# A change to a kernel

A Trainium2 kernel in raw Bass. Each change is traced through the code before it is run; then its result is given, and at the end why.

## The inputs

From the reference program:

~~~python
D_MODEL = 2048
BATCH = 1
SEQ = 512
DEPTH = 1
DEC_BATCH = 8
DEC_SEQ = 1
PAST_LEN = 4096
PAGE_SIZE = 128
N_GROUPS = 4
G_WIDTH = D_MODEL // N_GROUPS
A_CONV = 3
RET_HEADS = 4
RET_DK = G_WIDTH // RET_HEADS
RET_DV = G_WIDTH // RET_HEADS
RET_CHUNK = 128
ROPE_BASE = 10000.0
RWKV_HEAD = 64
RWKV_HEADS = G_WIDTH // RWKV_HEAD
W_LORA = 64
A_LORA = 64
G_LORA = 128
SHIFT_W = 3 * G_WIDTH + W_LORA + A_LORA + G_LORA
RWKV_GN_EPS = 64e-5
D_CONV = 31
N_MEM = 256
XA_HEADS = 4
XA_HD = D_MODEL // XA_HEADS
D_FF = 4 * D_MODEL
A_COLS = 3 * G_WIDTH
B_COLS = 4 * G_WIDTH
C_COLS = SHIFT_W
D_COLS = 2 * G_WIDTH
P_IN = A_COLS + B_COLS + C_COLS + D_COLS
EPS = 1e-6
kernel_name = 'hybrid_parallel_groups_decoder_step'
~~~

The reference program's inputs, by name, type and shape:

~~~text
x_prompt: float32 [1, 512, 2048]
x_sample: float32 [8, 1, 2048]
mem_prompt: float32 [1, 256, 2048]
state_conv_a: float32 [1, 8, 2, 512]
state_ret: float32 [1, 8, 4, 128, 128]
state_shift: float32 [1, 8, 1792]
state_wkv: float32 [1, 8, 8, 64, 64]
state_conv_d: float32 [1, 8, 30, 512]
cache_mem_k: float32 [1, 8, 256, 4, 512]
cache_mem_v: float32 [1, 8, 256, 4, 512]
g_mix: float32 [1, 2048]
w_in: float32 [1, 2048, 6400]
conv_a_w: float32 [1, 3, 512]
mu_c: float32 [1, 1792]
w0: float32 [1, 512]
w2: float32 [1, 64, 512]
a0: float32 [1, 512]
a2: float32 [1, 64, 512]
g2: float32 [1, 128, 512]
k_k: float32 [1, 512]
k_a: float32 [1, 512]
r_k: float32 [1, 512]
lnx_g: float32 [1, 512]
lnx_b: float32 [1, 512]
conv_d_w: float32 [1, 31, 512]
conv_d_b: float32 [1, 512]
ln_d_g: float32 [1, 512]
ln_d_b: float32 [1, 512]
w_out: float32 [1, 2048, 2048]
g_xa: float32 [1, 2048]
g_mem: float32 [1, 2048]
wq_x: float32 [1, 2048, 2048]
wk_x: float32 [1, 2048, 2048]
wv_x: float32 [1, 2048, 2048]
wo_x: float32 [1, 2048, 2048]
g_mlp: float32 [1, 2048]
w_up: float32 [1, 2048, 8192]
w_down: float32 [1, 8192, 2048]
g_final: float32 [2048]
~~~

## The kernel

This version passes the check below. Parts that the changes do not touch are left out, as marked.

~~~python
from contextlib import ExitStack
import numpy as np
import concourse.bass as bass
from concourse import mybir
F32 = mybir.dt.float32
F32R = mybir.dt.float32r
ACT = mybir.ActivationFunctionType
ALU = mybir.AluOpType
AX = mybir.AxisListType.X
P = 128
DM = 2048
KT = DM // P
NP = 512
NS = 8
T = NP + NS
H2 = T // 2
NM = 256
G = 512
GT = G // P
UK = 8
RING = 4
NA_T, NB_T, NC_T, ND_T = 12, 16, 14, 8
IN_T = NA_T + NB_T + NC_T + ND_T
C0, B0, D0, A0 = 0, NC_T, NC_T + NB_T, NC_T + NB_T + ND_T
FB = 8
FT = 4 * DM // P // FB
U_KV = 0
U_IN = U_KV + 2 * 2 * KT
U_OUT = U_IN + 2 * IN_T
U_Q = U_OUT + 2 * KT
U_O = U_Q + 2 * KT
U_MLP = U_O + 2 * KT
UNITS = U_MLP + FB * (2 * FT + KT)
CH = 64
LEVELS = 6
RC = 128
TAPS = 31
RWKV_EPS = 64e-5
EPS = 1e-6
PRM = {}
# ... lines 41 to 46 left out
PRM_W = _col
def constants():
# ... lines 49 to 54 left out
    blk = np.zeros((P, P), f)
# ... lines 56 to 72 left out
    same = blk > 0
    c["m_lt"] = (same & (s[:, None] < s[None, :])).astype(f)
    c["m_le"] = (s[:, None] <= t[None, :]).astype(f)
    lv = []
    for l in range(LEVELS):
        b = 1 << l
        lv.append((same & ((s[None, :] // b) % 2 == 1) & (s[:, None] // b == s[None, :] // b - 1)).astype(f))
# ... lines 80 to 90 left out
CST = {}
# ... lines 92 to 95 left out
CST_W = _col
W_COLS = 38400
OFF_X = 2 * KT * T
OFF_RSTD = OFF_X + KT * T
OFF_ACC = OFF_RSTD + T
OFF_SQ = OFF_ACC + T
OFF_STG = OFF_SQ + 2 * T
OFF_MISC = OFF_STG + 2 * T
OFF_Y = W_COLS - KT * T
XA_SCALE = float(512) ** -0.5
LD_SCALE = -float(np.exp(-0.5))
class Lane:
    def __init__(self, eng, sem):
        self.eng, self.sem, self.n, self.base = eng, sem, 0, 0
    def done(self, ins):
        self.n += 1
        ins.then_inc(self.sem, 1)
        self.eng.wait_ge(self.sem, self.base + self.n)
    def tell(self, ins, sem, value):
        ins.then_inc(sem, 1)
        self.eng.wait_ge(sem, value)
def program(nc, A, O):
    ctx = ExitStack()
    with ctx:
        sems = {}
        def S(name):
            if name not in sems:
                sems[name] = ctx.enter_context(nc.semaphore(name))
            return sems[name]
        def at(kind, name):
            parts = ("mem", "x", "o", "m", "f") if kind in ("sq", "acc") else ("mem", "x", "y", "o", "a", "m")
            return parts.index(name) * (KT + (kind == "acc"))
        def sb(name, shape, dt=F32):
            return ctx.enter_context(nc.sbuf_tensor(name, shape, dt))
# ... lines 130 to 133 left out
        ident, ones, swap, blk, eye2 = (sb(n, [P, CST[n][1]]) for n in ("ident", "ones", "swap", "blk", "eye2"))
        m_lt, m_le, m_lv, notfirst, epst = (sb(n, [P, CST[n][1]]) for n in ("m_lt", "m_le", "m_lv", "notfirst", "eps"))
        with nc.sbuf_tensor("work", [P, W_COLS], F32) as work:
# ... lines 137 to 140 left out
        with nc.sbuf_tensor("uh", [P, FT, T], F32R) as uh, nc.sbuf_tensor("ul", [P, FT, T], F32R) as ul:
# ... lines 142 to 144 left out
        sb("after", [P, 2 * FT * T - 2 * KT * NM])
        gp = ctx.enter_context(nc.psum_tensor("gp", [P, 2, 2, 512], F32))
        mp = ctx.enter_context(nc.psum_tensor("mp", [P, 4, 512], F32))
        pt = nc.dram_tensor("proj_scratch", [P, IN_T, T], F32, kind="Internal").ap()
        vt = nc.dram_tensor("v_scratch", [P, 2, DM], F32, kind="Internal").ap()
        xt = nc.dram_tensor("x_scratch", [P, KT, T], F32, kind="Internal").ap()
        def wk(off, *dims):
            n = int(np.prod(dims))
            v = work[:, off:off + n]
            if len(dims) == 2:
                v = v.rearrange("p (a b) -> p a b", a=dims[0])
            if len(dims) == 3:
                v = v.rearrange("p (a b c) -> p a b c", a=dims[0], b=dims[1])
            if len(dims) == 4:
                v = v.rearrange("p (a b c d) -> p a b c d", a=dims[0], b=dims[1], c=dims[2])
            return v
        def pr(name, j):
            c = PRM[name][0] + j
            return prm[:, c:c + 1]
        X = wk(OFF_X, KT, T)
# ... lines 165 to 170 left out
        Y = wk(OFF_Y, KT, T)
        def halves(ap):
            return ap.rearrange("p (h t) -> p h t", h=2)
        def tile(ap, n):
            if isinstance(n, int):
                return ap[:, n, :]
            return ap[:, bass.ds(n, 1), :].rearrange("p a t -> p (a t)")
        def gphalf(par):
            return gp[:, par, :, 0:H2]
# ... lines 180 to 182 left out
        NORMS = {"d": 0, "b": 1, "c": 2}
        PER_NORM = {"src": (1, 1, 1), "mean": (1, GT, GT), "var": (1, GT, GT), "std": (1, GT, GT), "xc": (GT, GT, GT), "sq": (GT, GT, GT)}
        def base(tag, what):
            return sum(PER_NORM[what][:NORMS[tag]])
        def norm_pe(pe, tag, lhsT, src, sqt, joint):
            pe.wait_ge(S("norm_src"), base(tag, "src") + 1)
            mean, var = (0, "norm_mean", src), (2, "norm_var", sqt)
            steps = [(j, *x) for x in (mean, var) for j in range(GT)] if joint else [(j, *x) for j in range(GT) for x in (mean, var)]
            for j, bank, sem, m in steps:
                if bank == 0 and not joint and j:
                    pe.wait_ge(S("norm_xc"), base(tag, "xc") + j)
                if bank == 2:
                    pe.wait_ge(S("norm_sq"), base(tag, "sq") + j + 1)
                    if not joint and j:
                        pe.wait_ge(S("norm_std"), base(tag, "std") + j)
                for h, (c0, c1) in enumerate(two_halves):
                    last = nc.tensor.matmul(mp[:, bank + h, 0:H2], lhsT[:, :], m[:, j, c0:c1],
                                            start=(j == 0 or not joint), stop=(j == GT - 1 or not joint))
                if not joint or j == GT - 1:
                    last.then_inc(S(sem), 1)
        def norm_act(act, tag, src, sqt, n, eps, joint):
            for j in range(GT):
                act.wait_ge(S("norm_xc"), base(tag, "xc") + j + 1)
                nc.scalar.activation(sqt[:, j, :], src[:, j, :], ACT.Square).then_inc(S("norm_sq"), 1)
                if not joint:
                    act.wait_ge(S("norm_var"), base(tag, "var") + j + 1)
                    nc.scalar.activation(halves(sqt[:, j, :]), mp[:, 2:4, 0:H2], ACT.Sqrt, scale=1.0 / n,
                                         bias=epst[:, eps:eps + 1]).then_inc(S("norm_std"), 1)
            if joint:
                act.wait_ge(S("norm_var"), base(tag, "var") + 1)
                nc.scalar.activation(halves(sqt[:, 0, :]), mp[:, 2:4, 0:H2], ACT.Sqrt, scale=1.0 / n,
                                     bias=epst[:, eps:eps + 1]).then_inc(S("norm_std"), 1)
        def norm_dve(dve, lane, tag, src, sqt, n, joint):
            for j in range(GT):
                dve.wait_ge(S("norm_mean"), base(tag, "mean") + (1 if joint else j + 1))
                nc.vector.scalar_tensor_tensor(out=halves(src[:, j, :]), in0=mp[:, 0:2, 0:H2], scalar=-1.0 / n,
                                               in1=halves(src[:, j, :]), op0=ALU.mult, op1=ALU.add).then_inc(S("norm_xc"), 1)
                if not joint:
                    dve.wait_ge(S("norm_std"), base(tag, "std") + j + 1)
                    lane.done(nc.vector.reciprocal(sqt[:, j, :], sqt[:, j, :]))
                    dve.wait_ge(S("norm_xc"), base(tag, "xc") + j + 1)
                    lane.done(nc.vector.tensor_tensor(src[:, j, :], src[:, j, :], sqt[:, j, :], ALU.mult))
            if joint:
                dve.wait_ge(S("norm_std"), base(tag, "std") + 1)
                dve.wait_ge(S("norm_xc"), base(tag, "xc") + GT)
                lane.done(nc.vector.reciprocal(sqt[:, 0, :], sqt[:, 0, :]))
                for j in range(GT):
                    lane.done(nc.vector.tensor_tensor(src[:, j, :], src[:, j, :], sqt[:, 0, :], ALU.mult))
# ... lines 231 to 236 left out
        def d_pe(pe):
            norm_pe(pe, "d", ones, d_c, d_t, True)
# ... lines 239 to 331 left out
        def bank(n, *dims):
            v = mp[:, n, 0:int(np.prod(dims))]
            return v.rearrange("p (a b) -> p a b", a=dims[0]) if len(dims) == 2 else v
        def b_act(act, lane):
            for s_ in ("a_done", "d_done"):
                act.wait_ge(S(s_), 1)
            act.wait_ge(S("mix_stored"), 16 * (1 + GT + 2))
            act.dma_start(b_in, pt[:, B0:B0 + NB_T, :]).then_inc(S("b_loaded"), 16)
            for n, t in (("cos", b_cos), ("sin", b_sin), ("dmat", wk(9360, 512)), ("qdec", wk(9872, 512)),
                         ("kdec", wk(10384, 512)), ("sel", wk(10896, 1024))):
                c, w = CST[n]
                act.dma_start(t, A["consts"][:, c:c + w]).then_inc(S("b_loaded"), 16)
            act.wait_ge(S("b_rotated"), 1)
            act.dma_start(b_st, A["st_ret"]).then_inc(S("b_st_loaded"), 16)
            act.wait_ge(S("b_st_loaded"), 16)
            for h in range(GT):
                nc.scalar.activation(b_st[:, :, h, :], b_st[:, :, h, :], ACT.Copy, scale=gam[h]).then_inc(S("b_st_dec"), 1)
            act.wait_ge(S("b_s_final"), 1)
            act.dma_start(O["ret_p"], b_s).then_inc(S("mix_stored"), 16)
            act.wait_ge(S("b_st_new"), NS * GT)
            act.dma_start(O["ret_s"], b_st).then_inc(S("mix_stored"), 16)
            norm_act(act, "b", b_o, b_t, RC, 0, False)
            act.wait_ge(S("b_normed"), 1)
            nc.scalar.activation(b_t, b_g, ACT.Sigmoid).then_inc(S("b_sig"), 1)
# ... lines 356 to 468 left out
        c_r, c_k, c_v = c_xs[:, 0:GT, :], c_xs[:, GT:2 * GT, :], c_xs[:, 2 * GT:3 * GT, :]
        c_a = wk(14560, GT, T)
        c_exc = wk(16640, GT, T)
        c_kk = wk(18720, GT, T)
        c_inc = wk(20800, GT, T)
        c_t = wk(22880, GT, T)
        c_o = wk(24960, GT, T)
# ... lines 476 to 481 left out
        x_kk, x_b, x_k, x_v, x_bc, x_kc = (wk(512 * n, GT, P) for n in range(6))
        n_b, n_k, n_v, n_kk = (wk(3072 + 512 * n, GT, P) for n in range(4))
        x_A, x_B = wk(5120, GT, P), wk(5632, GT, P)
        x_RB, x_RK, r_d, r_e = (wk(6144 + 256 * n, GT, CH) for n in range(4))
        c_S = wk(13520, GT, P)
        g_in, g_ex = wk(14032, GT, CH), wk(14288, GT, CH)
        x_Al, x_M, x_W, x_Y = (wk(22880 + 512 * n, GT, P) for n in range(4))
        x_MT, x_F, x_H = (wk(28072 + 512 * n, GT, P) for n in range(3))
        g_iv = wk(29608, GT, CH)
        n_tk, n_ty = n_kk, x_Y
        def over(t, n, w):
            return t.unsqueeze(1).broadcast_to([P, n, w])
        def c_act(act, lane):
            act.wait_ge(S("b_done"), 1)
            act.wait_ge(S("mix_stored"), 16 * (1 + GT + 2 + 2))
            act.dma_start(cx_in, pt[:, C0:C0 + NC_T, :]).then_inc(S("c_loaded"), 16)
            for t, n in ((c_sh, "st_shift"), (c_wa, "lora_wa"), (c_g2, "lora_g2")):
                act.dma_start(t, A[n]).then_inc(S("c_loaded"), 16)
            act.wait_ge(S("c_loaded"), 64)
            act.dma_start(O["shift"], cx_in[:, :, NP - 1:]).then_inc(S("mix_stored"), 16)
            act.wait_ge(S("c_shifted"), NC_T)
            nc.scalar.activation(c_xs[0:64, 12, :], c_xs[0:64, 12, :], ACT.Tanh).then_inc(S("c_act0"), 1)
            nc.scalar.activation(c_sg, c_xs[:, 13, :], ACT.Sigmoid).then_inc(S("c_act0"), 1)
            for n in range(GT):
                act.wait_ge(S("c_lora"), n + 1)
                nc.scalar.activation(halves(c_exc[:, n, :]), mp[:, 0:2, 0:H2], ACT.Sigmoid, bias=pr("w0", n)).then_inc(S("c_wa"), 1)
                nc.scalar.activation(halves(c_a[:, n, :]), mp[:, 2:4, 0:H2], ACT.Sigmoid, bias=pr("a0", n)).then_inc(S("c_wa"), 1)
            for n in range(GT):
                act.wait_ge(S("c_kk2"), n + 1)
                nc.scalar.activation(halves(c_t[:, n, :]), mp[:, (n % 2) * 2:(n % 2) * 2 + 2, 0:H2], ACT.Sqrt).then_inc(S("c_kkn"), 1)
            act.wait_ge(S("mix_stored"), 16 * (1 + GT + 2 + 2 + 1))
            act.wait_ge(S("c_vectors"), 1)
            act.dma_start(cs_S, A["st_wkv"]).then_inc(S("c_st_loaded"), 16)
            nc.scalar.activation(c_exc[:, :, NP:], c_exc[:, :, NP:], ACT.Exp).then_inc(S("c_sw"), 1)
            act.wait_ge(S("c_s_new"), 1)
            act.dma_start(O["wkv_s"], cs_S).then_inc(S("mix_stored"), 16)
            act.wait_ge(S("mix_stored"), 16 * (1 + GT + 2 + 2 + 1 + 1))
            lane.tell(nc.scalar.activation(g_in[:, 0, 0:1], epst[:, 0:1], ACT.Copy), S("c_area"), 1)
            for i in range(0, NP // CH):
                ts = bass.ds(i * CH, CH)
                act.wait_ge(S("c_state"), i + 1)
                nc.scalar.activation(g_in, c_inc[:, :, ts], ACT.Exp).then_inc(S("c_g"), 1)
                nc.scalar.activation(g_iv, c_inc[:, :, ts], ACT.Exp, scale=-1.0).then_inc(S("c_g"), 1)
                nc.scalar.activation(g_ex, c_exc[:, :, ts], ACT.Exp).then_inc(S("c_g"), 1)
                act.wait_ge(S("c_tr"), i * 4 + 1)
                nc.scalar.activation(n_b, bank(0, GT, P), ACT.Copy).then_inc(S("c_na"), 1)
                act.wait_ge(S("c_tr"), i * 4 + 3)
                nc.scalar.activation(n_v, bank(2, GT, P), ACT.Copy).then_inc(S("c_na"), 1)
                act.wait_ge(S("c_Y"), i + 1)
                nc.scalar.activation(x_Y, bank(3, GT, P), ACT.Copy).then_inc(S("c_Yc"), 1)
                for l in range(1, LEVELS):
                    act.wait_ge(S("c_W"), i * (LEVELS - 1) + l)
                    nc.scalar.activation(x_W, bank(0, GT, P), ACT.Copy).then_inc(S("c_Wc"), 1)
                act.wait_ge(S("c_T"), i * 2 + 2)
                nc.scalar.activation(n_ty, bank(0, GT, P), ACT.Copy, scale=-1.0).then_inc(S("c_Tc"), 1)
                act.wait_ge(S("c_H"), i + 1)
                nc.scalar.activation(x_H, bank(3, GT, P), ACT.Copy).then_inc(S("c_Hc"), 1)
            act.wait_ge(S("c_state"), NP // CH + 1)
            act.dma_start(O["wkv_p"], c_S).then_inc(S("mix_stored"), 16)
            norm_act(act, "c", c_o, c_t, 64, 1, False)
        def c_pe(pe):
# ... lines 543 to 564 left out
            for i in range(0, NP // CH):
                def four(bk, pairs, w=P):
                    for p in range(GT):
                        for q, (a, b) in enumerate(pairs):
                            last = nc.tensor.matmul(mp[:, bk, p * w:(p + 1) * w], a(p), b(p), start=(q == 0), stop=(q == len(pairs) - 1))
                    return last
                def of(t):
                    return lambda p: t[:, p, :]
                pe.wait_ge(S("c_x"), i * 11 + 11)
                for n, x in enumerate((x_bc, x_kc, x_v, x_kk)):
                    for p in range(GT):
                        last = nc.tensor.transpose(mp[:, n, p * P:(p + 1) * P], x[:, p, :], ident[:, :])
                    last.then_inc(S("c_tr"), 1)
                pe.wait_ge(S("c_na"), i * 2 + 2)
                pe.wait_ge(S("c_nd"), i * 2 + 2)
                four(0, [(of(x_b), of(x_kk))]).then_inc(S("c_P"), 1)
                four(1, [(of(x_k), of(x_kk))]).then_inc(S("c_P"), 1)
                four(2, [(of(x_b), of(r_d))], CH).then_inc(S("c_P"), 1)
                four(3, [(of(x_k), of(r_d))], CH).then_inc(S("c_P"), 1)
                pe.wait_ge(S("c_A0"), i + 1)
                for p in range(GT):
                    last = nc.tensor.transpose(mp[:, 0, p * P:(p + 1) * P], x_Al[:, p, :], ident[:, :])
                last.then_inc(S("c_W0"), 1)
                pe.wait_ge(S("c_Pm"), i * 4 + 4)
                four(3, [(of(x_B), of(n_v))]).then_inc(S("c_Y"), 1)
                for l in range(1, LEVELS):
                    pe.wait_ge(S("c_Al"), i * (LEVELS - 1) + l)
                    pe.wait_ge(S("c_M"), i * (2 * LEVELS - 1) + 2 * l)
                    four(0, [(of(x_Al), of(x_M))]).then_inc(S("c_W"), 1)
                    pe.wait_ge(S("c_Wc"), i * (LEVELS - 1) + l)
                    if l < LEVELS - 1:
                        four(1, [(of(x_MT), of(x_W))]).then_inc(S("c_Z"), 1)
                    four(2, [(of(x_W), of(x_MT))]).then_inc(S("c_Z"), 1)
                pe.wait_ge(S("c_M"), i * (2 * LEVELS - 1) + (2 * LEVELS - 1))
                pe.wait_ge(S("c_Yc"), i + 1)
                four(0, [(of(x_MT), of(x_Y))]).then_inc(S("c_T"), 1)
                four(1, [(of(x_MT), of(n_kk))]).then_inc(S("c_T"), 1)
                pe.wait_ge(S("c_Tc"), i + 1)
                pe.wait_ge(S("c_Tk"), i + 1)
                four(2, [(of(n_tk), of(n_b))]).then_inc(S("c_F"), 1)
                four(3, [(of(n_k), of(n_v)), (of(n_b), of(n_ty))]).then_inc(S("c_H"), 1)
                four(0, [(of(n_tk), of(x_RB))], CH).then_inc(S("c_R"), 1)
                pe.wait_ge(S("c_Re"), i + 1)
                four(1, [(of(n_v), of(x_RK)), (of(n_ty), of(x_RB)), (of(c_S), of(r_e))], CH).then_inc(S("c_out"), 1)
                pe.wait_ge(S("c_Fc"), i * GT + GT)
                four(2, [(of(x_F), of(c_S))]).then_inc(S("c_new"), 1)
# ... lines 611 to 618 left out
            for n in range(GT):
                pe.wait_ge(S("c_bonus"), GT if n < 2 else GT + n - 1)
                for h, (c0, c1) in enumerate(two_halves):
                    last = nc.tensor.matmul(mp[:, (n % 2) * 2 + h, 0:H2], c_g2[:, n * P:(n + 1) * P], c_sg[:, c0:c1], start=True, stop=True)
                last.then_inc(S("c_gate"), 1)
        def c_dve(dve, lane):
            V = nc.vector
# ... lines 626 to 629 left out
            for j in range(NC_T):
                V.scalar_tensor_tensor(out=c_xs[:, j, :], in0=c_xs[:, j, :], scalar=pr("mu_c", j), in1=cx_in[:, j, :],
                                       op0=ALU.mult, op1=ALU.add).then_inc(S("c_shifted"), 1)
            dve.wait_ge(S("c_shifted"), NC_T)
            for j in range(GT):
# ... lines 635 to 654 left out
            def by_seq(t):
                return t[:, :, NP:].rearrange("p g b -> p b g").unsqueeze(3).broadcast_to([P, NS, GT, 64])
# ... lines 657 to 678 left out
            lane.done(V.memset(work[:, 0:3072], 0.0))
            lane.tell(V.memset(c_S, 0.0), S("c_state"), 1)
            eye4 = over(ident[:, :], GT, P)
            for i in range(0, NP // CH):
                ts = bass.ds(i * CH, CH)
                dve.wait_ge(S("c_g"), i * 3 + 3)
                for x, a, g in ((x_kk, c_kk, g_ex), (x_b, c_a, g_iv), (x_k, c_k, g_iv), (x_v, c_v, None)):
                    for h in range(2):
                        ps, cs_ = slice(64 * h, 64 * h + 64), slice(CH * h, CH * h + CH)
                        if g is None:
                            ins = V.tensor_copy(x[ps, :, cs_], a[ps, :, ts])
                        else:
                            ins = V.tensor_tensor(x[ps, :, cs_], a[ps, :, ts], g[ps, :, :], ALU.mult)
                        ins.then_inc(S("c_x"), 1)
                V.tensor_tensor(r_d, c_r[:, :, ts], g_in, ALU.mult).then_inc(S("c_x"), 1)
                dve.wait_ge(S("c_x"), i * 11 + 9)
                end = g_in[:, :, CH - 1:CH].broadcast_to([P, GT, P])
                V.tensor_tensor(x_bc, x_b, end, ALU.mult).then_inc(S("c_x"), 1)
                V.tensor_tensor(x_kc, x_k, end, ALU.mult).then_inc(S("c_x"), 1)
                dve.wait_ge(S("c_tr"), i * 4 + 2)
                V.tensor_copy(n_k, bank(1, GT, P)).then_inc(S("c_nd"), 1)
                dve.wait_ge(S("c_tr"), i * 4 + 4)
                V.tensor_copy(n_kk, bank(3, GT, P)).then_inc(S("c_nd"), 1)
                def masked(n, x, m, w):
                    dve.wait_ge(S("c_P"), i * 4 + (n + 1))
                    V.tensor_tensor(x, bank(n, GT, w), over(m[:, :], GT, w), ALU.mult).then_inc(S("c_Pm"), 1)
                masked(0, x_A, m_lt, P)
                dve.wait_ge(S("c_Pm"), i * 4 + 1)
                V.tensor_tensor(x_Al, x_A, over(m_lv[:, 0:P], GT, P), ALU.mult).then_inc(S("c_A0"), 1)
                dve.wait_ge(S("c_A0"), i + 1)
                V.tensor_tensor(x_MT, eye4, x_Al, ALU.subtract).then_inc(S("c_M"), 1)
                masked(1, x_B, m_lt, P)
                masked(2, x_RB, m_le, CH)
                masked(3, x_RK, m_le, CH)
                dve.wait_ge(S("c_W0"), i + 1)
                V.tensor_tensor(x_M, eye4, bank(0, GT, P), ALU.subtract).then_inc(S("c_M"), 1)
                per = 2 * LEVELS - 1
                dve.wait_ge(S("c_M"), i * per + 1)
                for l in range(1, LEVELS):
                    V.tensor_tensor(x_Al, x_A, over(m_lv[:, l * P:(l + 1) * P], GT, P), ALU.mult).then_inc(S("c_Al"), 1)
                    dve.wait_ge(S("c_M"), i * per + 2 * l)
                    if l < LEVELS - 1:
                        dve.wait_ge(S("c_Z"), i * (per - 2) + (2 * l))
                        V.tensor_tensor(x_M, x_M, bank(1, GT, P), ALU.subtract).then_inc(S("c_M"), 1)
                    else:
                        dve.wait_ge(S("c_Z"), i * (per - 2) + (2 * l - 1))
                    V.tensor_tensor(x_MT, x_MT, bank(2, GT, P), ALU.subtract).then_inc(S("c_M"), 1)
                dve.wait_ge(S("c_T"), i * 2 + 2)
                V.tensor_copy(n_tk, bank(1, GT, P)).then_inc(S("c_Tk"), 1)
                dve.wait_ge(S("c_F"), i + 1)
                for p in range(GT):
                    V.scalar_tensor_tensor(out=x_F[:, p, :], in0=ident[:, :], scalar=g_in[:, p, CH - 1:CH], in1=mp[:, 2, p * P:(p + 1) * P],
                                           op0=ALU.mult, op1=ALU.subtract).then_inc(S("c_Fc"), 1)
                dve.wait_ge(S("c_R"), i + 1)
                V.tensor_tensor(r_e, r_d, bank(0, GT, CH), ALU.subtract).then_inc(S("c_Re"), 1)
                dve.wait_ge(S("c_out"), i + 1)
                V.tensor_copy(c_o[:, :, ts], bank(1, GT, CH)).then_inc(S("c_oc"), 1)
                dve.wait_ge(S("c_new"), i + 1)
                dve.wait_ge(S("c_Hc"), i + 1)
                V.tensor_tensor(c_S, bank(2, GT, P), x_H, ALU.add).then_inc(S("c_state"), 1)
            dve.wait_ge(S("c_state"), NP // CH + 1)
            dve.wait_ge(S("c_oc"), NP // CH)
# ... lines 741 to 754 left out
        def act_mix(act, lane):
# ... lines 756 to 762 left out
            act.wait_ge(S("mix_stored"), 16 * (1 + GT + 2 + 2 + 1 + 1 + 1))
        def pe_mix(pe):
            d_pe(pe)
            pe.wait_ge(S("d_done"), 1)
            b_pe(pe)
            pe.wait_ge(S("b_done"), 1)
            c_pe(pe)
        def dve_mix(dve, lane):
            d_dve(dve, lane)
            a_dve(dve, lane)
            b_dve(dve, lane)
            c_dve(dve, lane)
        HT = KT // 4
        NT = NP // P
        PH = 2 * HT
        NBUF = 5
        EV_Q = 2 * KT + IN_T + KT + 2
# ... lines 780 to 791 left out
        def piece(kind, h, i):
            return 16 * h + i + 8 * (kind == "v")
# ... lines 794 to 815 left out
        def act_sample_exp(act, h):
            act.wait_ge(S("s_bias"), h + 1)
            nc.scalar.activation(s_r, mp[:, 3, 0:NM], ACT.Exp, scale=XA_SCALE, bias=s_m[:, 1:2],
                                 accum_out=s_m[:, 2:3]).then_inc(S("s_exp"), 1)
# ... lines 820 to 912 left out
        def dve_norm(dve, lane, h):
            V = nc.vector
# ... lines 915 to 920 left out
        def dve_probs(dve, h):
            dve.wait_ge(S("t_tr"), h + 1)
            nc.vector.tensor_copy(p_t, mp[:, 0:2, :]).then_inc(S("t_pt"), 1)
        def dve_out(dve, h):
            for d in range(HT):
                dve.wait_ge(S("t_o"), h * HT + d + 1)
                nc.vector.tensor_copy(Y[:, h * HT + d, 0:NP], mp[:, d % 2, :]).then_inc(S("t_out"), 1)
        def dve_sample_norm(dve, lane, h):
            V = nc.vector
# ... lines 930 to 940 left out
        def dve_rows(dve, lane, h):
            dve.wait_ge(S("cache_used"), piece("v", h, 7) + 1)
            lane.tell(nc.vector.tensor_copy(o_r, mp[:, 2, :]), S("s_rows"), h + 1)
# ... lines 944 to 1025 left out
            def x_moving(k):
                return xh[:, k, :], xl[:, k, :]
            def m_moving(k):
                return mh[:, k, :], ml[:, k, :]
            def u_moving(k):
                return uh[:, k, :], ul[:, k, :]
            two = ((0, H2), (H2, T))
            def gemm_tile(name, n, t0, u0, moving=x_moving, cols=two, then=None):
                product(n + t0, n % 2, ((2 * (n % 2), 0), (2 * (n % 2) + 1, UK)), 2 * n + u0, moving, cols,
                        S("xl") if n == 0 else None, at("xl", name), then)
# ... lines 1036 to 1160 left out
            def turned_store(n):
                act.wait_ge(S("v_turned"), n + 1)
                act.dma_start(vt[:, :, n * P:(n + 1) * P], spare[:, n % 2, :, :]).then_inc(S(f"v_stored{n % 2}"), 16)
# ... lines 1164 to 1193 left out
            def hi_of_x(k, g):
                nc.scalar.activation(xh[:, k, :], X[:, k, :], ACT.Copy, scale=pr(g, k)).then_inc(S("xh"), 1)
# ... lines 1196 to 1297 left out
            def invert(k, n, r):
                dve.wait_ge(S("root"), k)
                lane.done(nc.vector.reciprocal(r[:, 0:n], r[:, 0:n]))
# ... lines 1301 to 1419 left out
_COLS = {"A": (0, 1536), "B": (1536, 3584), "C": (3584, 5376), "D": (5376, 6400)}
def _tiles(a):
    a = np.asarray(a)
    a = a.reshape(a.shape[:-1] + (a.shape[-1] // P, P))
    return np.moveaxis(np.moveaxis(a, -1, 0), -1, 1)
def _untile(a):
    a = np.moveaxis(np.moveaxis(a, 1, -1), 0, -1)
    return a.reshape(a.shape[:-2] + (-1,))
def _units(w, k_tiles):
    k, n = w.shape
    u = w.reshape(k_tiles // UK, UK, P, n // P, P).transpose(3, 0, 2, 1, 4)
    return u.reshape(-1, P, UK * P)
# ... lines 1432 to 1460 left out
_OUT = {"y_t": (P, KT, T), "mem_k": (P, KT, NM), "mem_v": (P, KT, NM), "conv_a_p": (P, GT, 2), "conv_a_s": (P, GT, 2, NS),
        "conv_d_p": (P, GT, TAPS - 1), "conv_d_s": (P, GT, NS, TAPS - 1), "shift": (P, NC_T, 1 + NS),
        "ret_p": (P, GT, P), "ret_s": (P, NS, GT, P), "wkv_p": (P, GT, P), "wkv_s": (P, NS * GT, 64)}
def kernel(**inputs):
# ... lines 1465 to 1468 left out
    dev_in = {n: nc.dram_tensor(f"in_{n}", a.shape, F32, kind="ExternalInput").ap() for n, a in arrays.items()}
    dev_out = {n: nc.dram_tensor(f"out_{n}", s, F32, kind="ExternalOutput").ap() for n, s in _OUT.items()}
# ... lines 1471 to 1475 left out
    wkv_p = np.stack([o["wkv_p"][64 * h:64 * h + 64, :, 64 * h:64 * h + 64] for h in range(2)], 0)
# ... lines 1477 to 1489 left out
~~~

## The check

Each version is built for the chip and then run in the instruction-level simulator with its race detector on. The run must end, and the outputs must be finite and agree with the reference within bounds. A version can fail by a data race, a semaphore race, a deadlock, NaN or inf, wrong values, a read of memory that it has not written, or a refusal by the build. The simulator fills memory that was never written with NaN and refuses most reads of bytes that still belong to an earlier tile.

## Change 1, to the kernel above

~~~diff
--- before.py
+++ after.py
@@ -70,13 +70,12 @@
     c["kdec"] = np.broadcast_to(np.stack([np.exp(lg[h] * (RC - 1 - i)) for h in range(4)], 1)[:, :, None], (P, 4, RC)).reshape(P, -1)
     s = np.arange(P) % CH
     t = np.arange(CH)
-    same = blk > 0
-    c["m_lt"] = (same & (s[:, None] < s[None, :])).astype(f)
+    c["m_lt"] = (s[:, None] < t[None, :]).astype(f)
     c["m_le"] = (s[:, None] <= t[None, :]).astype(f)
     lv = []
     for l in range(LEVELS):
         b = 1 << l
-        lv.append((same & ((s[None, :] // b) % 2 == 1) & (s[:, None] // b == s[None, :] // b - 1)).astype(f))
+        lv.append((((t[None, :] // b) % 2 == 1) & (s[:, None] // b == t[None, :] // b - 1)).astype(f))
     c["m_lv"] = np.stack(lv, 1).reshape(P, -1)
     c["notfirst"] = np.broadcast_to((np.arange(NP) % CH != 0).astype(f)[None], (P, NP))
     sel = np.zeros((P, NS, P), f)
@@ -479,16 +478,33 @@
         c_sh = wk(28584, NC_T, NS)
         cs_S, cs_p, cs_e = (wk(2048 * n, NS * GT, 64) for n in range(3))
         cs_v = wk(6144, NS * GT)
-        x_kk, x_b, x_k, x_v, x_bc, x_kc = (wk(512 * n, GT, P) for n in range(6))
-        n_b, n_k, n_v, n_kk = (wk(3072 + 512 * n, GT, P) for n in range(4))
-        x_A, x_B = wk(5120, GT, P), wk(5632, GT, P)
-        x_RB, x_RK, r_d, r_e = (wk(6144 + 256 * n, GT, CH) for n in range(4))
-        c_S = wk(13520, GT, P)
-        g_in, g_ex = wk(14032, GT, CH), wk(14288, GT, CH)
-        x_Al, x_M, x_W, x_Y = (wk(22880 + 512 * n, GT, P) for n in range(4))
-        x_MT, x_F, x_H = (wk(28072 + 512 * n, GT, P) for n in range(3))
-        g_iv = wk(29608, GT, CH)
-        n_tk, n_ty = n_kk, x_Y
+        QW = GT * CH
+        x_kk, x_b, x_k, x_bc, x_kc, g_in, g_iv, g_ex = (wk(5120 + QW * n, GT, CH) for n in range(8))
+        c_S = wk(13520, GT, CH)
+        OFF_W = ((0, 2048, 4096), (22880, OFF_Y + 8 * T, 28072))
+        w_er = tuple(tuple(wk(OFF_W[z][0] + 2 * QW * n, 2, GT, CH) for n in range(2)) for z in range(2))
+        w_nat = tuple(wk(OFF_W[z][0] + 4 * QW, 4, GT, CH) for z in range(2))
+        w_AB, w_RR, w_FR, w_MM = (tuple(wk(OFF_W[z][1] + 2 * QW * n, 2, GT, CH) for z in range(2)) for n in range(4))
+        w_Al, w_W, w_Y, w_H = (tuple(wk(OFF_W[z][2] + QW * n, GT, CH) for z in range(2)) for n in range(4))
+        w_banks = (mp[:, :, :], gp[:, :, :, :].rearrange("p a b c -> p (a b) c"))
+        NCH = NP // CH
+        STEPS, EVERY, AHEAD = 15, 8, 3
+        BY_PE = ("AB", "RR", "bk", "vk", "W0", "Y", "W1", "Z1", "W2", "Z2", "W3", "Z3", "W4", "Z4", "W5", "Z5", "T", "FR", "H", "out", "new")
+        BY_ACT = ("bk", "Y", "W1", "W2", "W3", "W4", "W5", "ty", "H")
+        BY_DVE = ("AB", "A0", "MT", "vk", "RR", "M", "A1", "A2", "U1", "A3", "U2", "A4", "U3", "A5", "U4", "U5", "tk", "FR", "o", "S")
+        GATES, SCALED = ("in", "iv", "ex"), ("kk", "b", "k", "rd", "bc", "kc", "eg")
+        def nth(table, i, what):
+            return i // 2 * len(table) + table.index(what) + 1
+        def quarter(z, n, half=None):
+            v = w_banks[z][:, n, :].rearrange("p (a g t) -> p a g t", a=2, g=GT)
+            return v if half is None else v[:, half, :, :]
+        def wkv_ticks(main, ahead):
+            for tick in range(-AHEAD, (NCH - 1) * EVERY + STEPS):
+                for i in range(NCH):
+                    if tick == i * EVERY - AHEAD:
+                        ahead(i)
+                    if 0 <= tick - i * EVERY < STEPS:
+                        main(i, i % 2, tick - i * EVERY + 1)
         def over(t, n, w):
             return t.unsqueeze(1).broadcast_to([P, n, w])
         def c_act(act, lane):
@@ -517,27 +533,35 @@
             act.dma_start(O["wkv_s"], cs_S).then_inc(S("mix_stored"), 16)
             act.wait_ge(S("mix_stored"), 16 * (1 + GT + 2 + 2 + 1 + 1))
             lane.tell(nc.scalar.activation(g_in[:, 0, 0:1], epst[:, 0:1], ACT.Copy), S("c_area"), 1)
-            for i in range(0, NP // CH):
-                ts = bass.ds(i * CH, CH)
-                act.wait_ge(S("c_state"), i + 1)
-                nc.scalar.activation(g_in, c_inc[:, :, ts], ACT.Exp).then_inc(S("c_g"), 1)
-                nc.scalar.activation(g_iv, c_inc[:, :, ts], ACT.Exp, scale=-1.0).then_inc(S("c_g"), 1)
-                nc.scalar.activation(g_ex, c_exc[:, :, ts], ACT.Exp).then_inc(S("c_g"), 1)
-                act.wait_ge(S("c_tr"), i * 4 + 1)
-                nc.scalar.activation(n_b, bank(0, GT, P), ACT.Copy).then_inc(S("c_na"), 1)
-                act.wait_ge(S("c_tr"), i * 4 + 3)
-                nc.scalar.activation(n_v, bank(2, GT, P), ACT.Copy).then_inc(S("c_na"), 1)
-                act.wait_ge(S("c_Y"), i + 1)
-                nc.scalar.activation(x_Y, bank(3, GT, P), ACT.Copy).then_inc(S("c_Yc"), 1)
+            def ahead(i):
+                ts = slice(i * CH, (i + 1) * CH)
+                if i:
+                    act.wait_ge(S("wkv_scaled"), i * len(SCALED))
+                nc.scalar.activation(g_in, c_inc[:, :, ts], ACT.Exp).then_inc(S("wkv_gates"), 1)
+                nc.scalar.activation(g_iv, c_inc[:, :, ts], ACT.Exp, scale=-1.0).then_inc(S("wkv_gates"), 1)
+                nc.scalar.activation(g_ex, c_exc[:, :, ts], ACT.Exp).then_inc(S("wkv_gates"), 1)
+            def main(i, z, step):
+                products, copies = S(f"wkv_products{z}"), S(f"wkv_copies{z}")
+                if step == 1:
+                    act.wait_ge(products, nth(BY_PE, i, "bk"))
+                    nc.scalar.activation(w_nat[z][:, 0:2, :, :], quarter(z, 0), ACT.Copy).then_inc(copies, 1)
+                if step == 2:
+                    act.wait_ge(products, nth(BY_PE, i, "Y"))
+                    nc.scalar.activation(w_Y[z], quarter(z, 1, 0), ACT.Copy).then_inc(copies, 1)
                 for l in range(1, LEVELS):
-                    act.wait_ge(S("c_W"), i * (LEVELS - 1) + l)
-                    nc.scalar.activation(x_W, bank(0, GT, P), ACT.Copy).then_inc(S("c_Wc"), 1)
-                act.wait_ge(S("c_T"), i * 2 + 2)
-                nc.scalar.activation(n_ty, bank(0, GT, P), ACT.Copy, scale=-1.0).then_inc(S("c_Tc"), 1)
-                act.wait_ge(S("c_H"), i + 1)
-                nc.scalar.activation(x_H, bank(3, GT, P), ACT.Copy).then_inc(S("c_Hc"), 1)
-            act.wait_ge(S("c_state"), NP // CH + 1)
-            act.dma_start(O["wkv_p"], c_S).then_inc(S("mix_stored"), 16)
+                    if step == 2 * l + 1:
+                        act.wait_ge(products, nth(BY_PE, i, f"W{l}"))
+                        nc.scalar.activation(w_W[z], quarter(z, 0, 0), ACT.Copy).then_inc(copies, 1)
+                if step == 13:
+                    act.wait_ge(products, nth(BY_PE, i, "T"))
+                    nc.scalar.activation(w_Y[z], quarter(z, 0, 0), ACT.Copy, scale=-1.0).then_inc(copies, 1)
+                if step == 14:
+                    act.wait_ge(products, nth(BY_PE, i, "H"))
+                    nc.scalar.activation(w_H[z], quarter(z, 0, 0), ACT.Copy).then_inc(copies, 1)
+            wkv_ticks(main, ahead)
+            for h in range(2):
+                act.wait_ge(S("wkv_updates1"), nth(BY_DVE, NCH - 1, "S"))
+                act.dma_start(O["wkv_p"][64 * h:64 * h + 64, :, 64 * h:64 * h + 64], c_S[64 * h:64 * h + 64, :, :]).then_inc(S("mix_stored"), 16)
             norm_act(act, "c", c_o, c_t, 64, 1, False)
         def c_pe(pe):
             pe.wait_ge(S("c_act0"), 2)
@@ -562,52 +586,85 @@
                 for q in range(4):
                     last = nc.tensor.matmul(mp[:, q, :], blk[:, :], work[:, 4096 + 512 * q:4096 + 512 * (q + 1)], start=True, stop=True)
                 last.then_inc(S("c_eb"), 1)
-            for i in range(0, NP // CH):
-                def four(bk, pairs, w=P):
+            def eight(z, bk, half, a, b, start=True, stop=True):
+                for p in range(GT):
+                    for h in range(2):
+                        r = slice(64 * h, 64 * h + 64)
+                        c = half * QW + p * CH
+                        last = nc.tensor.matmul(w_banks[z][r, bk, c:c + CH], a[r, p, :], b[r, p, :], start=start, stop=stop)
+                return last
+            def turn(z, bk, half, x):
+                for p in range(GT):
+                    for h in range(2):
+                        r = slice(64 * h, 64 * h + 64)
+                        c = half * QW + p * CH
+                        last = nc.tensor.matmul(w_banks[z][r, bk, c:c + CH], x[r, p, :], eye2[r, :], start=True, stop=True)
+                return last
+            def main(i, z, step):
+                products, copies, updates = S(f"wkv_products{z}"), S(f"wkv_copies{z}"), S(f"wkv_updates{z}")
+                er, nat, AB, RR, FR, MM = w_er[z][i // 2 % 2], w_nat[z], w_AB[z], w_RR[z], w_FR[z], w_MM[z]
+                n_b, n_k, n_v, n_kk = (nat[:, n, :, :] for n in range(4))
+                r_d, r_e, x_F = er[:, 1, :, :], FR[:, 1, :, :], FR[:, 0, :, :]
+                x_RB, x_RK = RR[:, 0, :, :], RR[:, 1, :, :]
+                x_M, x_MT = MM[:, 0, :, :], MM[:, 1, :, :]
+                ts = slice(i * CH, (i + 1) * CH)
+                if step == 1:
+                    pe.wait_ge(S("wkv_scaled"), i * len(SCALED) + SCALED.index("k") + 1)
+                    if i >= 2:
+                        pe.wait_ge(updates, nth(BY_DVE, i - 2, "S"))
+                    eight(z, 2, 0, x_b, x_kk)
+                    eight(z, 2, 1, x_k, x_kk).then_inc(products, 1)
+                    pe.wait_ge(S("wkv_scaled"), i * len(SCALED) + SCALED.index("rd") + 1)
+                    eight(z, 3, 0, x_b, r_d)
+                    eight(z, 3, 1, x_k, r_d).then_inc(products, 1)
+                    pe.wait_ge(S("wkv_scaled"), i * len(SCALED) + SCALED.index("kc") + 1)
+                    turn(z, 0, 0, x_bc)
+                    turn(z, 0, 1, x_kc).then_inc(products, 1)
+                    turn(z, 1, 0, c_v[:, :, ts])
+                    turn(z, 1, 1, x_kk).then_inc(products, 1)
+                if step == 2:
+                    pe.wait_ge(updates, nth(BY_DVE, i, "A0"))
+                    pe.wait_ge(copies, nth(BY_ACT, i, "bk"))
+                    turn(z, 0, 0, w_Al[z]).then_inc(products, 1)
+                    pe.wait_ge(updates, nth(BY_DVE, i, "vk"))
+                    eight(z, 1, 0, AB[:, 1, :, :], n_v).then_inc(products, 1)
+                for l in range(1, LEVELS):
+                    if step == 2 * l + 1:
+                        pe.wait_ge(updates, nth(BY_DVE, i, "A1" if l == 1 else f"U{l - 1}"))
+                        eight(z, 0, 0, w_Al[z], x_M).then_inc(products, 1)
+                    if step == 2 * l + 2:
+                        pe.wait_ge(copies, nth(BY_ACT, i, f"W{l}"))
+                        if l < LEVELS - 1:
+                            eight(z, 2, 0, x_MT, w_W[z])
+                        eight(z, 2, 1, w_W[z], x_MT).then_inc(products, 1)
+                if step == 13:
+                    pe.wait_ge(updates, nth(BY_DVE, i, "U5"))
+                    pe.wait_ge(copies, nth(BY_ACT, i, "Y"))
+                    eight(z, 0, 0, x_MT, w_Y[z])
+                    eight(z, 1, 0, x_MT, n_kk).then_inc(products, 1)
+                if step == 14:
+                    pe.wait_ge(updates, nth(BY_DVE, i, "tk"))
+                    eight(z, 1, 0, n_kk, n_b)
+                    eight(z, 1, 1, n_kk, x_RB).then_inc(products, 1)
+                    pe.wait_ge(copies, nth(BY_ACT, i, "ty"))
                     for p in range(GT):
-                        for q, (a, b) in enumerate(pairs):
-                            last = nc.tensor.matmul(mp[:, bk, p * w:(p + 1) * w], a(p), b(p), start=(q == 0), stop=(q == len(pairs) - 1))
-                    return last
-                def of(t):
-                    return lambda p: t[:, p, :]
-                pe.wait_ge(S("c_x"), i * 11 + 11)
-                for n, x in enumerate((x_bc, x_kc, x_v, x_kk)):
+                        for h in range(2):
+                            r, c = slice(64 * h, 64 * h + 64), p * CH
+                            nc.tensor.matmul(w_banks[z][r, 0, c:c + CH], n_k[r, p, :], n_v[r, p, :], start=True, stop=False)
+                            last = nc.tensor.matmul(w_banks[z][r, 0, c:c + CH], n_b[r, p, :], w_Y[z][r, p, :], start=False, stop=True)
+                    last.then_inc(products, 1)
+                if step == 15:
+                    pe.wait_ge(updates, nth(BY_DVE, i, "FR"))
+                    pe.wait_ge(S("wkv_start") if i == 0 else S(f"wkv_updates{1 - z}"), 1 if i == 0 else nth(BY_DVE, i - 1, "S"))
                     for p in range(GT):
-                        last = nc.tensor.transpose(mp[:, n, p * P:(p + 1) * P], x[:, p, :], ident[:, :])
-                    last.then_inc(S("c_tr"), 1)
-                pe.wait_ge(S("c_na"), i * 2 + 2)
-                pe.wait_ge(S("c_nd"), i * 2 + 2)
-                four(0, [(of(x_b), of(x_kk))]).then_inc(S("c_P"), 1)
-                four(1, [(of(x_k), of(x_kk))]).then_inc(S("c_P"), 1)
-                four(2, [(of(x_b), of(r_d))], CH).then_inc(S("c_P"), 1)
-                four(3, [(of(x_k), of(r_d))], CH).then_inc(S("c_P"), 1)
-                pe.wait_ge(S("c_A0"), i + 1)
-                for p in range(GT):
-                    last = nc.tensor.transpose(mp[:, 0, p * P:(p + 1) * P], x_Al[:, p, :], ident[:, :])
-                last.then_inc(S("c_W0"), 1)
-                pe.wait_ge(S("c_Pm"), i * 4 + 4)
-                four(3, [(of(x_B), of(n_v))]).then_inc(S("c_Y"), 1)
-                for l in range(1, LEVELS):
-                    pe.wait_ge(S("c_Al"), i * (LEVELS - 1) + l)
-                    pe.wait_ge(S("c_M"), i * (2 * LEVELS - 1) + 2 * l)
-                    four(0, [(of(x_Al), of(x_M))]).then_inc(S("c_W"), 1)
-                    pe.wait_ge(S("c_Wc"), i * (LEVELS - 1) + l)
-                    if l < LEVELS - 1:
-                        four(1, [(of(x_MT), of(x_W))]).then_inc(S("c_Z"), 1)
-                    four(2, [(of(x_W), of(x_MT))]).then_inc(S("c_Z"), 1)
-                pe.wait_ge(S("c_M"), i * (2 * LEVELS - 1) + (2 * LEVELS - 1))
-                pe.wait_ge(S("c_Yc"), i + 1)
-                four(0, [(of(x_MT), of(x_Y))]).then_inc(S("c_T"), 1)
-                four(1, [(of(x_MT), of(n_kk))]).then_inc(S("c_T"), 1)
-                pe.wait_ge(S("c_Tc"), i + 1)
-                pe.wait_ge(S("c_Tk"), i + 1)
-                four(2, [(of(n_tk), of(n_b))]).then_inc(S("c_F"), 1)
-                four(3, [(of(n_k), of(n_v)), (of(n_b), of(n_ty))]).then_inc(S("c_H"), 1)
-                four(0, [(of(n_tk), of(x_RB))], CH).then_inc(S("c_R"), 1)
-                pe.wait_ge(S("c_Re"), i + 1)
-                four(1, [(of(n_v), of(x_RK)), (of(n_ty), of(x_RB)), (of(c_S), of(r_e))], CH).then_inc(S("c_out"), 1)
-                pe.wait_ge(S("c_Fc"), i * GT + GT)
-                four(2, [(of(x_F), of(c_S))]).then_inc(S("c_new"), 1)
+                        for h in range(2):
+                            r, c = slice(64 * h, 64 * h + 64), p * CH
+                            nc.tensor.matmul(w_banks[z][r, 3, c:c + CH], n_v[r, p, :], x_RK[r, p, :], start=True, stop=False)
+                            nc.tensor.matmul(w_banks[z][r, 3, c:c + CH], w_Y[z][r, p, :], x_RB[r, p, :], start=False, stop=False)
+                            last = nc.tensor.matmul(w_banks[z][r, 3, c:c + CH], c_S[r, p, :], r_e[r, p, :], start=False, stop=True)
+                    last.then_inc(products, 1)
+                    eight(z, 2, 1, x_F, c_S).then_inc(products, 1)
+            wkv_ticks(main, lambda i: None)
             norm_pe(pe, "c", blk, c_o, c_t, False)
             for n in range(GT):
                 pe.wait_ge(S("c_rk"), n + 1)
@@ -676,68 +733,75 @@
                     lane.done(V.tensor_reduce(cs_v, cs_p, AX, ALU.add))
             lane.done(V.tensor_copy(c_o[:, :, NP:], sums.rearrange("p b g -> p g b")))
             dve.wait_ge(S("c_area"), 1)
-            lane.done(V.memset(work[:, 0:3072], 0.0))
-            lane.tell(V.memset(c_S, 0.0), S("c_state"), 1)
-            eye4 = over(ident[:, :], GT, P)
-            for i in range(0, NP // CH):
-                ts = bass.ds(i * CH, CH)
-                dve.wait_ge(S("c_g"), i * 3 + 3)
-                for x, a, g in ((x_kk, c_kk, g_ex), (x_b, c_a, g_iv), (x_k, c_k, g_iv), (x_v, c_v, None)):
-                    for h in range(2):
-                        ps, cs_ = slice(64 * h, 64 * h + 64), slice(CH * h, CH * h + CH)
-                        if g is None:
-                            ins = V.tensor_copy(x[ps, :, cs_], a[ps, :, ts])
+            lane.tell(V.memset(c_S, 0.0), S("wkv_start"), 1)
+            def ahead(i):
+                z, ts = i % 2, slice(i * CH, (i + 1) * CH)
+                er = w_er[z][i // 2 % 2]
+                scaled = S("wkv_scaled")
+                dve.wait_ge(S("wkv_gates"), len(GATES) * (i + 1))
+                if i:
+                    dve.wait_ge(S(f"wkv_products{1 - z}"), nth(BY_PE, i - 1, "vk"))
+                V.tensor_tensor(x_kk, c_kk[:, :, ts], g_ex, ALU.mult).then_inc(scaled, 1)
+                V.tensor_tensor(x_b, c_a[:, :, ts], g_iv, ALU.mult).then_inc(scaled, 1)
+                V.tensor_tensor(x_k, c_k[:, :, ts], g_iv, ALU.mult).then_inc(scaled, 1)
+                V.tensor_tensor(er[:, 1, :, :], c_r[:, :, ts], g_in, ALU.mult).then_inc(scaled, 1)
+                end = g_in[:, :, CH - 1:CH].broadcast_to([P, GT, CH])
+                dve.wait_ge(scaled, i * len(SCALED) + SCALED.index("b") + 1)
+                V.tensor_tensor(x_bc, x_b, end, ALU.mult).then_inc(scaled, 1)
+                dve.wait_ge(scaled, i * len(SCALED) + SCALED.index("k") + 1)
+                V.tensor_tensor(x_kc, x_k, end, ALU.mult).then_inc(scaled, 1)
+                V.tensor_tensor(er[:, 0, :, :], over(eye2[:, :], GT, CH), end, ALU.mult).then_inc(scaled, 1)
+            def main(i, z, step):
+                products, copies, updates = S(f"wkv_products{z}"), S(f"wkv_copies{z}"), S(f"wkv_updates{z}")
+                AB, RR, FR, MM = w_AB[z], w_RR[z], w_FR[z], w_MM[z]
+                x_A, x_M, x_MT = AB[:, 0, :, :], MM[:, 0, :, :], MM[:, 1, :, :]
+                eyes = over(eye2[:, :], GT, CH)
+                def both(m):
+                    return m.unsqueeze(1).unsqueeze(1).broadcast_to([P, 2, GT, CH])
+                def level(l):
+                    V.tensor_tensor(w_Al[z], x_A, over(m_lv[:, l * CH:(l + 1) * CH], GT, CH), ALU.mult).then_inc(updates, 1)
+                if step == 1:
+                    dve.wait_ge(products, nth(BY_PE, i, "AB"))
+                    V.tensor_tensor(AB, quarter(z, 2), both(m_lt[:, :]), ALU.mult).then_inc(updates, 1)
+                    dve.wait_ge(updates, nth(BY_DVE, i, "AB"))
+                    level(0)
+                    dve.wait_ge(updates, nth(BY_DVE, i, "A0"))
+                    V.tensor_tensor(x_MT, eyes, w_Al[z], ALU.subtract).then_inc(updates, 1)
+                    dve.wait_ge(products, nth(BY_PE, i, "vk"))
+                    V.tensor_copy(w_nat[z][:, 2:4, :, :], quarter(z, 1)).then_inc(updates, 1)
+                    V.tensor_tensor(RR, quarter(z, 3), both(m_le[:, :]), ALU.mult).then_inc(updates, 1)
+                if step == 2:
+                    dve.wait_ge(products, nth(BY_PE, i, "W0"))
+                    V.tensor_tensor(x_M, eyes, quarter(z, 0, 0), ALU.subtract).then_inc(updates, 1)
+                    dve.wait_ge(updates, nth(BY_DVE, i, "MT"))
+                    level(1)
+                for l in range(1, LEVELS):
+                    if step == 2 * l + 1 and l < LEVELS - 1:
+                        dve.wait_ge(products, nth(BY_PE, i, f"W{l}"))
+                        level(l + 1)
+                    if step == 2 * l + 2:
+                        dve.wait_ge(products, nth(BY_PE, i, f"Z{l}"))
+                        if l < LEVELS - 1:
+                            dve.wait_ge(updates, nth(BY_DVE, i, "M" if l == 1 else f"U{l - 1}"))
+                            V.tensor_tensor(MM, MM, quarter(z, 2), ALU.subtract).then_inc(updates, 1)
                         else:
-                            ins = V.tensor_tensor(x[ps, :, cs_], a[ps, :, ts], g[ps, :, :], ALU.mult)
-                        ins.then_inc(S("c_x"), 1)
-                V.tensor_tensor(r_d, c_r[:, :, ts], g_in, ALU.mult).then_inc(S("c_x"), 1)
-                dve.wait_ge(S("c_x"), i * 11 + 9)
-                end = g_in[:, :, CH - 1:CH].broadcast_to([P, GT, P])
-                V.tensor_tensor(x_bc, x_b, end, ALU.mult).then_inc(S("c_x"), 1)
-                V.tensor_tensor(x_kc, x_k, end, ALU.mult).then_inc(S("c_x"), 1)
-                dve.wait_ge(S("c_tr"), i * 4 + 2)
-                V.tensor_copy(n_k, bank(1, GT, P)).then_inc(S("c_nd"), 1)
-                dve.wait_ge(S("c_tr"), i * 4 + 4)
-                V.tensor_copy(n_kk, bank(3, GT, P)).then_inc(S("c_nd"), 1)
-                def masked(n, x, m, w):
-                    dve.wait_ge(S("c_P"), i * 4 + (n + 1))
-                    V.tensor_tensor(x, bank(n, GT, w), over(m[:, :], GT, w), ALU.mult).then_inc(S("c_Pm"), 1)
-                masked(0, x_A, m_lt, P)
-                dve.wait_ge(S("c_Pm"), i * 4 + 1)
-                V.tensor_tensor(x_Al, x_A, over(m_lv[:, 0:P], GT, P), ALU.mult).then_inc(S("c_A0"), 1)
-                dve.wait_ge(S("c_A0"), i + 1)
-                V.tensor_tensor(x_MT, eye4, x_Al, ALU.subtract).then_inc(S("c_M"), 1)
-                masked(1, x_B, m_lt, P)
-                masked(2, x_RB, m_le, CH)
-                masked(3, x_RK, m_le, CH)
-                dve.wait_ge(S("c_W0"), i + 1)
-                V.tensor_tensor(x_M, eye4, bank(0, GT, P), ALU.subtract).then_inc(S("c_M"), 1)
-                per = 2 * LEVELS - 1
-                dve.wait_ge(S("c_M"), i * per + 1)
-                for l in range(1, LEVELS):
-                    V.tensor_tensor(x_Al, x_A, over(m_lv[:, l * P:(l + 1) * P], GT, P), ALU.mult).then_inc(S("c_Al"), 1)
-                    dve.wait_ge(S("c_M"), i * per + 2 * l)
-                    if l < LEVELS - 1:
-                        dve.wait_ge(S("c_Z"), i * (per - 2) + (2 * l))
-                        V.tensor_tensor(x_M, x_M, bank(1, GT, P), ALU.subtract).then_inc(S("c_M"), 1)
-                    else:
-                        dve.wait_ge(S("c_Z"), i * (per - 2) + (2 * l - 1))
-                    V.tensor_tensor(x_MT, x_MT, bank(2, GT, P), ALU.subtract).then_inc(S("c_M"), 1)
-                dve.wait_ge(S("c_T"), i * 2 + 2)
-                V.tensor_copy(n_tk, bank(1, GT, P)).then_inc(S("c_Tk"), 1)
-                dve.wait_ge(S("c_F"), i + 1)
-                for p in range(GT):
-                    V.scalar_tensor_tensor(out=x_F[:, p, :], in0=ident[:, :], scalar=g_in[:, p, CH - 1:CH], in1=mp[:, 2, p * P:(p + 1) * P],
-                                           op0=ALU.mult, op1=ALU.subtract).then_inc(S("c_Fc"), 1)
-                dve.wait_ge(S("c_R"), i + 1)
-                V.tensor_tensor(r_e, r_d, bank(0, GT, CH), ALU.subtract).then_inc(S("c_Re"), 1)
-                dve.wait_ge(S("c_out"), i + 1)
-                V.tensor_copy(c_o[:, :, ts], bank(1, GT, CH)).then_inc(S("c_oc"), 1)
-                dve.wait_ge(S("c_new"), i + 1)
-                dve.wait_ge(S("c_Hc"), i + 1)
-                V.tensor_tensor(c_S, bank(2, GT, P), x_H, ALU.add).then_inc(S("c_state"), 1)
-            dve.wait_ge(S("c_state"), NP // CH + 1)
-            dve.wait_ge(S("c_oc"), NP // CH)
+                            dve.wait_ge(updates, nth(BY_DVE, i, f"U{l - 1}"))
+                            V.tensor_tensor(x_MT, x_MT, quarter(z, 2, 1), ALU.subtract).then_inc(updates, 1)
+                if step == 13:
+                    dve.wait_ge(products, nth(BY_PE, i, "T"))
+                    V.tensor_copy(w_nat[z][:, 3, :, :], quarter(z, 1, 0)).then_inc(updates, 1)
+                if step == 14:
+                    dve.wait_ge(products, nth(BY_PE, i, "FR"))
+                    V.tensor_tensor(FR, w_er[z][i // 2 % 2], quarter(z, 1), ALU.subtract).then_inc(updates, 1)
+                if step == 15:
+                    dve.wait_ge(products, nth(BY_PE, i, "out"))
+                    V.tensor_copy(c_o[:, :, i * CH:(i + 1) * CH], quarter(z, 3, 0)).then_inc(updates, 1)
+                    dve.wait_ge(products, nth(BY_PE, i, "new"))
+                    dve.wait_ge(copies, nth(BY_ACT, i, "H"))
+                    V.tensor_tensor(c_S, quarter(z, 2, 1), w_H[z], ALU.add).then_inc(updates, 1)
+            wkv_ticks(main, ahead)
+            dve.wait_ge(S("wkv_updates0"), nth(BY_DVE, NCH - 2, "S"))
+            dve.wait_ge(S("wkv_updates1"), nth(BY_DVE, NCH - 1, "S"))
             lane.tell(V.tensor_copy(work[:, 29608:29609], c_o[:, 0, 0:1]), S("norm_src"), 3)
             norm_dve(dve, lane, "c", c_o, c_t, 64, False)
             for j in range(GT):
@@ -760,7 +824,7 @@
             b_act(act, lane)
             c_act(act, lane)
             act.wait_ge(S("c_bonus"), 2 * GT)
-            act.wait_ge(S("mix_stored"), 16 * (1 + GT + 2 + 2 + 1 + 1 + 1))
+            act.wait_ge(S("mix_stored"), 16 * (1 + GT + 2 + 2 + 1 + 1 + 2))
         def pe_mix(pe):
             d_pe(pe)
             pe.wait_ge(S("d_done"), 1)
~~~

### Trace

1. The hunks in order.
- Constants: `m_lt` and each `m_lv` level shrink from 128 to 64 columns, and `same` is dropped.
- Buffers: compact [P, GT, CH] tiles in `work`, set z=0/1; `w_banks` = `mp` and `gp`; tables `BY_PE`, `BY_ACT`, `BY_DVE`; the `wkv_ticks` schedule.
- `c_act`: gates run ahead, copies follow steps, two `wkv_p` stores.
- `c_pe`: 64x64 products by half.
- `c_dve`: scaling ahead, updates by step.
- `act_mix`: the store count rises by one.

2. Addresses. T=520, so OFF_X=16640, OFF_Y=30080 and QW=256.
- z=0: er 0..1024, nat 1024..2048, AB/RR/FR/MM 2048..4096, Al/W/Y/H 4096..5120.
- Shared x and g tiles: 5120..7168, with `g_in` at 6400. `c_S`: 13520..13776.
- z=1: er and nat 22880..24928, below `c_o` at 24960; 34240..36288; 28072..29096.
- The first z=1 range is `c_t`, written next by the norm. The second is tiles 8..11 of `Y` (to 36320). No printed line places another live value there during the loop; lines 476-481 are left out.
No printed buffers collide.

3. Does the early gate write at 6400 hit sample data? `ahead(0)` has no wait of its own, but ACT has passed `c_s_new` and the wait for the `wkv_s` store. The sample buffers printed are 0..6144 plus `cs_v` 6144..6176, so 6400..7168 is beyond them. DVE writes 0..1024 and 5120.. only after `c_area` and `wkv_gates`. The early reads of `c_inc` and `c_exc` follow `c_vectors` and `c_s_new`; their DVE writers are partly left out in `c_dve`.

4. Counts.
- PE issues AB, RR, bk, vk (step 1), W0, Y (2), W1, Z1 through W5, Z5 (3..12), T (13), FR, H (14), out, new (15): 21, in `BY_PE` order.
- ACT: bk, Y, W1..W5, ty, H: 9.
- DVE: AB, A0, MT, vk, RR; M, A1; A2; U1; A3; U2; A4; U3; A5; U4; U5; tk; FR; o, S: 20, in table order. Step 11 adds none because `l < LEVELS - 1` is false.
- `ahead` issues 7 scaled items, in `SCALED` order.
Chunk i runs ticks 8i..8i+14 and chunk i+2 starts at 8i+16, so one parity never overlaps itself and `nth` is exact. For i=7, S is 3*20+20=80.

5. Deadlock. At tick 8i-3 every engine does chunk i-2 step 14, chunk i-1 step 6, then `ahead(i)`. ACT's `ahead(i)` needs `wkv_scaled` 7i, all issued by `ahead(i-1)`. DVE's needs those gates and vk of i-1, from tick 8i-8. PE waits only for work of earlier steps: step 2 for A0, bk and vk; 3 for A1; 4 for W1; 14 for tk and ty; 15 for FR and S of i-1 (tick 8i+6, before 8i+14). ACT and DVE wait for PE products of the same step, and DVE's step 15 for ACT's step 14. First trip: step 15 of i=0 uses `wkv_start`. No cycle.

6. PSUM banks of one z.
- Bank 0: bk is read by ACT, then W0 waits `"bk"`. DVE reads W0 as M, and W1 waits A1, later than M. Each W copy is waited for at the next even step, so T at 13 is safe; H waits `"ty"`.
- Bank 1: Y waits DVE's `"vk"`; T waits ACT's `"Y"`; FR waits `"tk"`.
- Bank 2: Z1 follows A1, hence the AB read. Z(l+1) follows U(l). `new` follows FR, hence U5.
- Bank 3: `out` follows FR, hence the RR read.
- Chunk i+2 waits S of chunk i, which waited for the H copy, so all four banks are free.
No cross-engine overlap remains.

7. Are the two `h` products in one bank a collision of row tiles? h=0 contracts partitions 0-63 into 0-63, and h=1 contracts 64-127 into 64-127. The Trainium skill's PSUM page gives measured collisions per bank and 32-partition quadrant; these quadrants differ. It also quotes a vendor rule that different row tiles must not share a bank at one time, which leaves some doubt. Against the measured rule it is clean.

8. Accumulation. H issues `start=True, stop=False`, then the closing matmul, for one (p, h) before the next; `out` does three. The next p's start clears bits, not data, in those quadrants, and finished sums are not added to again. Legal.

9. SBUF reuse.
- x tiles: chunk i overwrites them after vk of i-1, PE's last read.
- `w_Al`: A(l+1) waits W(l). `w_W`: the copy for W(l+1) waits a product issued after Z(l).
- `MM`: U(l) waits Z(l), and W(l+1) waits U(l).
- `n_kk` is overwritten by tk after T, `w_Y` by ty after T.
- `c_S` is rewritten after `new`, behind both of its reads.
- er is indexed by `i // 2 % 2`, so chunk i+2's `ahead` at tick 8i+13 misses the er that FR of chunk i reads.

10. Is `eg` ordered before FR on DVE? For i=0..6 the next `ahead` waits gates that ACT issued after `wkv_scaled` reached 7(i+1). For i=7 that is 56, and nobody waits for 56; PE stops at kc, 55. FR comes sixteen ticks later, after many DVE instructions, and DVE has waited for `updates` of its own AB, issued after `eg`. The Trainium skill's PSUM page calls the VectorE queue strict FIFO, and its VectorE page reports the stale read gone with one intervening DVE op. Ordered by AB's completion, provided the detector counts it so.

11. Values. Rows 64h+s use `m_lt` as s<t in the chunk, the old diagonal block. `turn` gives x.T with `eye2` as moving operand, provided `eye2` is two stacked 64-identities (`constants` is partly left out). nat holds bc, kc, v, kk transposed, matching the old names. FR half 0 is diag(end) minus tk·b, half 1 is r_d minus R: the old `x_F` and `r_e`. The dropped zeroing served only the off-diagonal blocks, and every compact tile is fully written.

12. Operands. DVE instructions take one PSUM input each. `both(m)` has three free dims, the count the existing `by_seq` produces. Each matmul output stays in one bank.

13. Stores. Two `wkv_p` stores write the diagonal blocks, the only ones `kernel` reads: `[64 * h:64 * h + 64, :, 64 * h:64 * h + 64]`. The off-diagonal part of that DRAM output stays unwritten but is not returned. Count: the wait for `... + 1 + 1 + 2` covers both.

14. Tail. `norm_src` comes after S of chunks 6 and 7, so the norm's use of `mp` and of `c_t` follows every loop read.

15. Weighing. No certain fault was found. The riskiest new access is FR's read of `eg` in chunk 7, closed by `dve.wait_ge(updates, nth(BY_DVE, i, "AB"))`. Lesser doubts are the unseen owners of `Y` tiles 8..11, earlier `gp` traffic and the row-tile rule. The forecast is a pass.

Verdict before the run: it passes the check (chance of passing: 77 in 100).

### Result

The version passed the check. It also gave the right result on a Trainium2 chip.

## Why change 1 passed

A near version failed with a data race:

~~~text
PsumBankConflict: PSUM bank conflict (core 0): Activation READ(mp) and the earlier DVE READ(mp) both use PSUM bank 4, partitions 0-31, and nothing orders them: the earlier instruction is DVE instruction #604 and engine Activation is only synchronized with DVE instructions through #602.
Prior Instruction I-34395 : DVE TensorCopy wait:S[wkv_products0]>=17 out=[dt.float32@work_set+1792:[[38400, 128], [1, 256]]] in=[dt.float32@mp_set+256:[[2048, 128], [1, 256]]]  update:S[wkv_updates0]++1
[cut]
~~~

From that version to this one:

~~~diff
--- before.py
+++ after.py
@@ -642,5 +642,5 @@
                     pe.wait_ge(copies, nth(BY_ACT, i, "Y"))
                     eight(z, 0, 0, x_MT, w_Y[z])
-                    eight(z, 0, 1, x_MT, n_kk).then_inc(products, 1)
+                    eight(z, 1, 0, x_MT, n_kk).then_inc(products, 1)
                 if step == 14:
                     pe.wait_ge(updates, nth(BY_DVE, i, "tk"))
@@ -790,5 +790,5 @@
                 if step == 13:
                     dve.wait_ge(products, nth(BY_PE, i, "T"))
-                    V.tensor_copy(w_nat[z][:, 3, :, :], quarter(z, 0, 1)).then_inc(updates, 1)
+                    V.tensor_copy(w_nat[z][:, 3, :, :], quarter(z, 1, 0)).then_inc(updates, 1)
                 if step == 14:
                     dve.wait_ge(products, nth(BY_PE, i, "FR"))
~~~

The place where the order could most easily have broken is step 13. PE's T makes two products that two engines evacuate under one wait: ACT reads `quarter(z, 0, 0)` and DVE copies the other into `w_nat[z][:, 3, :, :]`, both after `nth(BY_PE, i, "T")`. Nothing orders these two reads against each other. They are safe because `eight(z, 1, 0, x_MT, n_kk)` and `quarter(z, 1, 0)` put the second product in bank 1 of the set while ACT reads bank 0.

The near version put it in half 1 of bank 0. Its message names the pair's prior side: a DVE TensorCopy waiting `S[wkv_products0]>=17`, and T is the 17th of `BY_PE`; it reads `mp_set+256`, the second half of the first bank, and writes `work_set+1792`, which is nat's fourth tile (1024+3*256). The Activation read is cut, but it is likely the `scale=-1.0` copy. The rule, from the message and the PSUM skill page: two engines may not access one bank and quadrant unordered, reads against reads and disjoint columns included.

Bank 1 is free for T: Y's copy is waited for by `pe.wait_ge(copies, nth(BY_ACT, i, "Y"))`, and FR waits `"tk"` before it writes there again.

The trace in hindsight. Step 6 decided it, though it names T only as "T at 13 is safe" and "T waits ACT's `"Y"`"; it never sets ACT's ty read beside DVE's tk copy, the pair that the near version broke.

Step 2 is loose in "(to 36320)": that is where tiles 8..11 of `Y` end, while the z=1 range itself ends at 34240+2048=36288, as its own list says.

Step 5 holds, though its list of PE's waits leaves out step 1, which waits for `wkv_scaled` of `ahead(i)`, run three ticks earlier, and from chunk 2 on for S of chunk i-2.

Step 15's doubts over `Y`, `gp` and row tiles are settled by the pass in the simulator, and the right result came on the chip. Steps 2, 3 and 11 lean on left-out lines.

To carry over. When one product group is evacuated by two engines under a single semaphore value, check that their PSUM reads fall in different banks or quadrants; disjoint columns of one bank do not suffice, even for two reads.
